# A change to a kernel

A Trainium2 kernel in raw Bass. Each change is traced through the code before it is run; then its result is given, and at the end why.

## The inputs

From the reference program:

~~~python
D_MODEL = 1024
BATCH = 1
SEQ = 512
DEPTH = 1
GRID_W = 64
CTX_LEN = 256
EPS = 1e-6
N_MOD = 6
SSD_EXPAND = 2
D_SSD = SSD_EXPAND * D_MODEL
SSD_HEADDIM = 64
SSD_HEADS = D_SSD // SSD_HEADDIM
SSD_GROUPS = 4
SSD_HPG = SSD_HEADS // SSD_GROUPS
SSD_STATE = 128
SSD_CONV = 3
SSD_CHUNK = 128
D_BC = SSD_GROUPS * SSD_STATE
D_XBC = D_SSD + 2 * D_BC
DT_MIN = 1e-3
DT_MAX = 1e-1
ATT_HEADS = 16
ATT_KV_HEADS = 4
ATT_GROUP = ATT_HEADS // ATT_KV_HEADS
ATT_HEADDIM = 64
WINDOW = 128
ATT_BLOCK = 128
D_Q = ATT_HEADS * ATT_HEADDIM
D_KV = ATT_KV_HEADS * ATT_HEADDIM
ROPE_BASE = 10000.0
D_FF = 2816
FFN_CONV = 3
N_BRANCH = 2
Z0 = 0
XBC0 = Z0 + D_SSD
DT0 = XBC0 + D_XBC
Q0 = DT0 + 2 * SSD_HEADS
K0 = Q0 + D_Q
V0 = K0 + D_KV
G0 = V0 + D_KV
D_IN = G0 + N_BRANCH * D_MODEL
DEPTH_2 = 4
N_MIXERS = 3
N_SGU_LAYERS = (DEPTH_2 + 2) // 3
N_RWKV_LAYERS = (DEPTH_2 + 1) // 3
N_MLA_LAYERS = DEPTH_2 // 3
RMS_EPS = 1e-6
SGU_WIDTH = 2 * D_MODEL
SGU_CHUNK = 128
SGU_GROUPS = 8
MLA_ROPE = 64
def setup_inputs(seed=0):
    out = dict(first_inputs(seed))
    for name, value in second_inputs(seed + 1).items():
        if name != "x":
            out[name + "_2"] = value
    return out
def setup_inputs(seed=0):
    import zlib
    import numpy as np
    out = dict(_drawn_inputs(seed))
    spreads = {}
    factors = {'ctx': 3.501,
     'b_mod': 4.769,
     'norm1_g': 3.985,
     'norm2_g': 3.273,
     'ssd_conv_b': 8.0,
     'ssd_d': 26.944,
     'ssd_norm_g': 6.044,
     'att_sink': 8.0,
     'ffn_conv_b': 8.0,
     'ctx_2': 4.617,
     'c_ctx_2': 2.815,
     'sgu_gain_2': 8.0,
     'sgu_b_s_2': 8.0,
     'rwkv_w_lora1_2': 4.47,
     'rwkv_w_lora2_2': 4.64,
     'rwkv_a0_2': 8.0,
     'rwkv_k_k_2': 8.0,
     'rwkv_k_a_2': 8.0,
     'rwkv_ln_gain_2': 8.0,
     'rwkv_ln_bias_2': 8.0,
     'mla_q_norm_2': 8.0,
     'mla_kv_norm_2': 8.0,
     'mla_w_uq_2': 3.778,
     'mla_qk_gain_q_2': 8.0,
     'mla_qk_gain_k_2': 8.0}
    for name, (base, spread) in spreads.items():
        noise = np.random.default_rng([zlib.crc32(name.encode()), seed]).standard_normal(out[name].shape)
        drawn = base * np.exp(spread * noise) if base else spread * noise
        out[name] = __import__('jax').numpy.asarray(drawn.astype(out[name].dtype))
    for name, factor in factors.items():
        out[name] = (out[name] * factor).astype(out[name].dtype)
    return out
~~~

## The kernel

This version passes the check below. Parts that the changes do not touch are left out, as marked.

~~~python
from contextlib import ExitStack
import concourse.bass as bass
import numpy as np
from concourse import mybir
from concourse.alu_op_type import AluOpType as ALU
F32 = mybir.dt.float32
ACT = mybir.ActivationFunctionType
AX = mybir.AxisListType
P = 128
D = 1024
KD = D // P
TL, TC = 512, 256
# ... lines 13 to 32 left out
CH = 64
BLK = 32
NBLK = 2 * T // CH
NC = T // CH
LORA = 64
MH, NOPE, ROPE, VD = 16, 128, 64, 128
# ... lines 39 to 59 left out
WSLOT = 5120
# ... lines 61 to 69 left out
A_HC = A_HL + KD * TL
A_W = A_HC + KD * TC
# ... lines 72 to 87 left out
        half, lo = f % 32, f % 32 < 16
# ... lines 89 to 116 left out
def prepare(inp):
    g = {n: np.asarray(v) for n, v in inp.items()}
    rows = lambda v: np.broadcast_to(v.reshape(1, -1), (P, v.size))
    half = lambda v: np.concatenate([v, v]).reshape(P, 1)
# ... lines 121 to 175 left out
def prepare2(g, a, ktile):
# ... lines 177 to 187 left out
    both = lambda w: tiles(np.concatenate([w[0], w[1]], 1))
# ... lines 189 to 200 left out
    both = lambda w: np.concatenate([w[0::2], w[1::2]], 3).reshape(MH // 2, P, -1)
    heads = np.zeros((MH, P, Mla.WORDS), np.float32)
# ... lines 203 to 209 left out
class Chip:
# ... lines 211 to 213 left out
        self.psum = ctx.enter_context(nc.psum_tensor("psum", [P, 8, 512], F32))
# ... lines 215 to 225 left out
    def sem(self, name):
        turn = self.n_stages % 2
        num = FIRST_SEM + turn * STAGE_SEMS + self.n_sems[turn]
        self.n_sems[turn] += 1
        assert self.n_sems[turn] <= STAGE_SEMS, name
        with self.nc.semaphore(name, num=num) as handle:
            return handle
# ... lines 233 to 235 left out
    def view(self, at, *shape):
        n = int(np.prod(shape))
        v = self.sbuf[:, at:at + n]
        if len(shape) == 2:
            v = v.rearrange("p (a b) -> p a b", b=shape[1])
        if len(shape) == 3:
            v = v.rearrange("p (a b c) -> p a b c", b=shape[1], c=shape[2])
        return v
    def bank(self, b, n=512, at=0):
        return self.psum[:, b, at:at + n]
# ... lines 246 to 263 left out
class Weights:
    def __init__(self, chip, name, n, words):
        self.chip, self.dram, self.n, self.words = chip, chip.dram[name], n, words
# ... lines 267 to 270 left out
    def view(self, u, *shape):
        return self.chip.view(A_W + self.slot(u) * WSLOT, *shape)
# ... lines 273 to 281 left out
    def landed(self, eng, i, u):
# ... lines 283 to 288 left out
    last = None
    for n, (w, x) in enumerate(pairs):
        last = nc.tensor.matmul(out, w, x, start=(n == 0), stop=(n == len(pairs) - 1))
# ... lines 292 to 300 left out
        self.chip, self.nc = chip, chip.nc
# ... lines 302 to 318 left out
        for at, name in ((A_VEC, "vec"), (A_CONST, "const"), (A_XL, "x_in"), (A_XC, "ctx1_in")):
# ... lines 320 to 356 left out
        self.rows = chip.view(A_WORK, n, 512)[0:2]
        self.cond_ready, self.copied, self.turned = (chip.sem(weights + s) for s in ("_cond", "_copied", "_turned"))
# ... lines 359 to 388 left out
class SideModulation:
# ... lines 390 to 395 left out
        self.chip, self.nc = chip, chip.nc
        self.slot = [chip.view(SIDE + b * D, D) for b in range(self.SLOTS)]
        self.rows = chip.view(SIDE + self.SLOTS * D, 3, D)
        self.banks = chip.psum[:, 6:8].rearrange("p b w -> p (b w)")
        self.sums = chip.view(A_SIDE, self.SLOTS, 2)
        self.out = chip.view(A_MOD1, 2 * KD + self.FIRST + self.LATER, 2)
        self.landed = [chip.lasting(f"side_landed{b}") for b in range(self.SLOTS)]
# ... lines 403 to 414 left out
    def plan(self, host, i, u):
# ... lines 416 to 424 left out
        before = len(steps[0]) if u == 1 else 0
        earlier = before if kinds[0] == kind else 0
# ... lines 427 to 429 left out
    def load(self, pool, host, i, u):
        for b, uses, block, kind in self.plan(host, i, u):
            src = self.chip.dram["w_side"][bass.ds(block, 1)].rearrange("o p k -> (o p) k")
# ... lines 433 to 451 left out
class Norm(Stage):
# ... lines 453 to 458 left out
        at = self.work
# ... lines 460 to 464 left out
    def scalar(self, act):
# ... lines 466 to 472 left out
        done = 0
# ... lines 474 to 479 left out
    def tensor(self, pe):
        done = 0
# ... lines 482 to 521 left out
        at = A_W + D
# ... lines 523 to 551 left out
            last = self.nc.tensor.transpose(self.dt_wide()[:, P * t:P * t + P], self.dt_raw[:, P * t:P * t + P], self.chip.const("ident"))
# ... lines 553 to 556 left out
        for first, to, n in ((0, 2, NT - 2), (NT - 2, 0, 2)):
# ... lines 558 to 653 left out
class SsdStates(Stage):
# ... lines 655 to 661 left out
        self.state = [chip.view(SSDW + d * D_SSD, 4, 512) for d in range(2)]
        self.weight = chip.view(A_SMALL, 32)
        self.decay = chip.view(A_SMALL + 32, 64)
# ... lines 665 to 701 left out
    def tensor(self, pe):
        t = self.nc.tensor
        ident = self.chip.const("ident")
# ... lines 705 to 749 left out
        self.state = [chip.view(SSDW + (1 + d) * D_SSD, D_SSD) for d in range(2)]
        at = SSDW + 3 * D_SSD
# ... lines 752 to 869 left out
            def out(q):
                dve.wait_ge(self.multiplied, 16 * i + 2 * q + 2)
                for m in range(2):
                    tile = 2 * q + m
                    last = v.scalar_tensor_tensor(self.xbc[:, tile, bass.ds(i * P + 2 * P, P)], self.chunk[:, tile],
                                                  c.vec("ssd_d", tile, 1), self.y_bank(q, m), ALU.mult, ALU.add)
                last.then_inc(self.evac, 1)
# ... lines 877 to 937 left out
class Attention(Stage):
# ... lines 939 to 943 left out
        at = ATT + KD * TL
# ... lines 945 to 948 left out
        self.mask = chip.view(at, 3 * P)
# ... lines 950 to 980 left out
    def tensor(self, pe):
# ... lines 982 to 1021 left out
        for g in range(KV):
# ... lines 1023 to 1026 left out
            for n in range(4):
# ... lines 1028 to 1040 left out
                done = sum([4, 5, 5, 4][:n])
# ... lines 1042 to 1059 left out
    def scalar(self, act):
# ... lines 1061 to 1080 left out
        for g in range(KV):
            context(g, 0, range(4))
            for n in range(4):
# ... lines 1084 to 1094 left out
                done = sum([4, 5, 5, 4][:n])
# ... lines 1096 to 1107 left out
    def vector(self, dve):
        v, c = self.nc.vector, self.chip
        dve.wait_ge(self.tables_in, 32)
        def rotate(g):
            for n in range(3):
                to = self.k[:, TC:T] if n == 0 else self.q[n - 1]
# ... lines 1114 to 1135 left out
        def out(g, n):
            dve.wait_ge(self.summed, 4 * g + n + 1)
            v.tensor_copy(self.y[:, 2 * g:2 * g + 2, P * n:P * n + P], c.bank(6, 2 * P).rearrange("p (m q) -> p m q", q=P)
                          ).then_inc(self.out, 1)
# ... lines 1140 to 1168 left out
        at = ATT + KD * TL
# ... lines 1170 to 1213 left out
    def __init__(self, chip, name, kt, y, gate, y_ctx=None, gate_ctx=None):
# ... lines 1215 to 1257 left out
        self.half = self.kt // 2
# ... lines 1259 to 1265 left out
        at = 0
# ... lines 1267 to 1344 left out
        at = FFN_G + KF * TL
# ... lines 1346 to 1364 left out
        S = StrassenResidual
# ... lines 1366 to 1388 left out
        a, S = self.nc.scalar, StrassenResidual
# ... lines 1390 to 1406 left out
        v, S = self.nc.vector, StrassenResidual
# ... lines 1408 to 1462 left out
def block1(chip, side):
# ... lines 1464 to 1466 left out
    part = lambda n, who: mod[:, 8 * n:8 * n + 8, who]
# ... lines 1468 to 1498 left out
        self.sums = chip.view(A_SMALL, 4, nt)
# ... lines 1500 to 1546 left out
        at = SGU_V + KG * T
# ... lines 1548 to 1554 left out
        self.sums = chip.view(A_SMALL, 4, nt)
# ... lines 1556 to 1656 left out
        at = SGU_V + KG * T
# ... lines 1658 to 1667 left out
        self.sums = chip.view(A_SMALL, 4, 4)
# ... lines 1669 to 1690 left out
        S = StrassenResidual
# ... lines 1692 to 1722 left out
        a, S = self.nc.scalar, StrassenResidual
# ... lines 1724 to 1742 left out
        v, S = self.nc.vector, StrassenResidual
# ... lines 1744 to 1799 left out
def sgu_layer(chip, layer, j, nt, side=None):
# ... lines 1801 to 1838 left out
class Mla(Stage):
    WORDS = 8 * NOPE + 6 * 2 * ROPE + 2 * 2 * VD
# ... lines 1841 to 1846 left out
        at = MLAW
# ... lines 1848 to 1881 left out
    def rows(self, h):
# ... lines 1883 to 1887 left out
    def words(self, h):
        tile = self.w.view(h % 2, self.WORDS)
        part = lambda a, k, m: tile[:, a:a + k * m].rearrange("p (k m) -> p k m", m=m)
# ... lines 1891 to 1893 left out
    def tensor(self, pe):
        t, c = self.nc.tensor, self.chip
        ones = c.const("ones")
        def queries(h):
# ... lines 1898 to 1998 left out
    def scalar(self, act):
        a, c = self.nc.scalar, self.chip
        act.dma_start(self.tables, c.dram["rope_mla"]).then_inc(self.tables_in, 16)
        def queries(h):
# ... lines 2003 to 2159 left out
    both = [(h_lat, TL, 0), (h_ctx, TC, TL)]
# ... lines 2161 to 2172 left out
TERMS = 5
BATCH = 4
BATCHES = NC // BATCH
# ... lines 2176 to 2188 left out
        at = RWKV
# ... lines 2190 to 2194 left out
        at = A_W + 2 * D
        self.a_sums = {n: chip.view(at + i * self.HALF * P, self.HALF, P) for i, n in enumerate(StrassenResidual.A_SUMS)}
        at = A_W + WSLOT + 2 * D
# ... lines 2198 to 2217 left out
    def bank(self, i):
        return self.chip.bank(i, self.WIDTH)
    def vector(self, dve):
        v, S = self.nc.vector, StrassenResidual
# ... lines 2222 to 2238 left out
        for h, at, n in self.parts:
# ... lines 2240 to 2244 left out
        for h, at, n in self.parts:
# ... lines 2246 to 2281 left out
        S = StrassenResidual
# ... lines 2283 to 2324 left out
        a, S = self.nc.scalar, StrassenResidual
# ... lines 2326 to 2366 left out
class RwkvTerms(Stage):
# ... lines 2368 to 2371 left out
        at = RWKV
        self.starts, self.strict, at = chip.view(at, T), chip.view(at + T, BLK), at + T + BLK
# ... lines 2374 to 2388 left out
        at = A_HL + TERMS * T
        self.rrk, self.products = row(0), row(1)
        at += 2 * T
        self.slice = [chip.view(at + u * 2 * P, 2, P) for u in range(2)]
        assert at + 4 * P <= A_W
        at = A_W + self.w.slot(0) * WSLOT + self.w.words
        self.blocks, at = chip.view(at, NBLK, BLK), at + NBLK * BLK
        self.inverse, self.inverse_t, at = *(chip.view(at + i * BLK * BLK, BLK * BLK)[0:4 * NBLK] for i in range(2)), at + 2 * BLK * BLK
        self.inverse_products = chip.view(at, BLK * BLK // 4)
        assert at + BLK * BLK // 4 <= A_W + self.w.slot(0) * WSLOT + WSLOT
        self.decays = chip.view(DECAYS, KD, 2, NC)
# ... lines 2400 to 2403 left out
        self.blocks_stored, self.first_terms, self.masks_in, self.inverse_stored = (
            chip.lasting("terms_" + n) for n in "blocks_stored first_terms masks_in inverse_stored".split())
# ... lines 2406 to 2419 left out
    def each(self, eng, first, step, last):
        first(0, 0, 0)
        for i in range(0, KD // 2 - 1):
            for u in range(2):
                step(2 * i + u, u, i, True)
        step(KD - 2, 0, KD // 2 - 1, False)
        last(KD - 1, 1, KD // 2 - 1)
    def sync(self, sp):
# ... lines 2428 to 2433 left out
        def store(m, u, i):
            to = d["terms"][3 * m:3 * m + 3]
            width = BATCH * TERMS * CH
            flat = [o.rearrange("p c n e -> p (c n e)").rearrange("p (b w) -> p b w", w=width) for o in self.out[u]]
# ... lines 2438 to 2449 left out
        sp.dma_start(self.chip.view(self.masks_at, len(SCAN_MASKS) * CH), d["scan_const"][:, T + BLK:]).then_inc(self.masks_in, 16)
        load(0, 0)
        load(1, 1)
        for m in range(KD):
            store(m, m % 2, m // 2)
            if m == 0:
                sp.wait_ge(self.blocks_stored, 2 * self.BLOCKS_STORED)
                sp.dma_start(self.inverse, d["blocks"][0]).then_inc(self.first_blocks, 16)
            if m == KD - 2:
                sp.wait_ge(self.stored[0], self.STORED * 2)
                sp.wait_ge(self.bonus_stored[0], 16 * (KD // 2))
                sp.dma_start(self.scan_terms[0], d["terms"][0].rearrange("p d w -> p (d w)")).then_inc(self.first_terms, 16)
                sp.wait_ge(self.first_inverse, 1)
                sp.dma_start(d["inverse"][0, 0], self.inverse).then_inc(self.inverse_stored, 16)
                sp.dma_start(d["inverse"][0, 1], self.inverse_t).then_inc(self.inverse_stored, 16)
    def store_blocks(self, sp, m):
        blocks = self.chip.dram["blocks"][m].rearrange("(q k) (i c) -> q i k c", q=4, c=BLK)
        for q in range(4):
            sp.dma_start(blocks[q], self.blocks[BLK * q:BLK * q + BLK]).then_inc(self.blocks_stored, 16)
    def gpsimd(self, pool):
        g = self.nc.gpsimd
        self.w.landed(pool, 0, 0)
        pool.sem_inc(self.directed, 2)
        lora2 = self.w.view(0, KD, 2 * P)
        def cut(m, u):
            g.tensor_copy(self.slice[u].rearrange("p q e -> p (q e)"), one(lora2, m)).then_inc(self.sliced, 1)
# ... lines 2476 to 2512 left out
        pool.wait_ge(self.inverse_stored, 32)
    def tensor(self, pe):
# ... lines 2515 to 2519 left out
        def lora(m, u):
            pe.wait_ge(self.sliced, m + 1)
            for q in range(2):
                for d in range(2):
# ... lines 2524 to 2527 left out
                    hs = slice(LORA * d, LORA * d + LORA)
                    halves(self.lora_bank(q, d), self.slice[u][hs, q], self.mids[hs, q]).then_inc(self.lora, 1)
        def norm(m):
            pe.wait_ge(self.squared, m + 1)
            pe.wait_ge(self.done, m + 1)
# ... lines 2533 to 2541 left out
        def blocks(m, u):
            pe.wait_ge(self.done, m + 2)
            pe.sem_inc(self.pe_waited, 1)
            for d, (row, col) in enumerate(((0, 2), (2, 0))):
                o = self.out[u][d]
                for c in range(NC):
                    for r in range(2):
                        for h in range(2):
                            hs, rows, cols = slice(CH * h, CH * h + CH), CH * h + BLK * r, BLK * (NC * d + c)
                            b = slice(BLK * r, BLK * r + BLK)
                            last = t.matmul(self.wide(3)[rows:rows + BLK, cols:cols + BLK], o[hs, c, row, b], o[hs, c, col, b], start=True, stop=True)
            last.then_inc(self.block_sums, 1)
        def step(m, u, i, more):
            first(m + 1, 1 - u, i)
            pe.wait_ge(self.activated, 4 * m + 7)
            pe.sem_inc(self.pe_waited, 1)
            blocks(m, u)
# ... lines 2559 to 2561 left out
    def scalar(self, act):
        a = self.nc.scalar
        for u in range(2):
            act.sem_inc(self.stored[u], self.STORED)
        a.activation(self.one_minus_ka, self.chip.vec("k_a"), ACT.Copy, scale=-1.0, bias=1.0)
        act.drain()
        def factors(m, u, i):
# ... lines 2569 to 2575 left out
            act.wait_ge(self.done, m + 1)
# ... lines 2577 to 2585 left out
        def terms(m, u, i):
            act.wait_ge(self.stored[u], self.STORED * i + self.STORED)
            by_chunk = lambda x: x.rearrange("p (c e) -> p c e", e=CH)
            for d in range(2):
# ... lines 2590 to 2595 left out
                a.activation(one(self.decays, m)[:, d], whole, ACT.Exp, scale=-LOG_DECAY).then_inc(self.exped, 1)
# ... lines 2597 to 2599 left out
        def step(m, u, i, more):
            terms(m, u, i)
            factors(m + 1, 1 - u, i + u)
        self.each(act, factors, step, terms)
    def vector(self, dve):
        v = self.nc.vector
        by_chunk = lambda x: x.rearrange("p (c e) -> p c e", e=CH)
        dve.sem_inc(self.done, 1)
# ... lines 2608 to 2627 left out
        def terms(m, u, i):
# ... lines 2629 to 2641 left out
            dve.drain().then_inc(self.done, 1)
        def blocks(m, u, i):
            dve.wait_ge(self.blocks_stored, self.BLOCKS_STORED * m + self.BLOCKS_STORED)
            dve.wait_ge(self.block_sums, m + 1)
            v.tensor_tensor(self.blocks, self.wide(3).rearrange("p (k c) -> p k c", c=BLK), across(self.strict, NBLK), ALU.mult
                            ).then_inc(self.blocks_out, 1)
        def step(m, u, i, more):
            terms(m, u, i)
            factors(m + 1, 1 - u, i + u)
            blocks(m, u, i)
        def last(m, u, i):
            terms(m, u, i)
            blocks(m, u, i)
        dve.sem_inc(self.blocks_out, 1)
        dve.sem_inc(self.blocks_stored, self.BLOCKS_STORED)
# ... lines 2657 to 2664 stand in the diff
        self.before = before
        self.masks_at = before.masks_at
        at = RWKV + T + BLK + 8 * T
        self.terms = before.scan_terms + [chip.view(at, 2 * BATCH * TERMS * CH)]
        at += 2 * BATCH * TERMS * CH
        single = lambda i: [chip.view(at + (2 * i + d) * BATCH * CH, BATCH, CH) for d in range(2)]
        self.qa, self.a = (single(i) for i in range(2))
        self.v = [single(i) for i in range(2, 2 + BATCHES)]
        at += (4 + 2 * BATCHES) * BATCH * CH
        double = lambda i: [chip.view(at + (2 * i + d) * BATCH * 2 * CH, BATCH, 2, CH) for d in range(2)]
        self.p_lg, self.mb_b, self.mg_g, self.w, self.nh_h = (double(i) for i in range(5))
        at += 10 * BATCH * 2 * CH
# ... lines 2677 to 2684 stand in the diff
        at += 2 * NBLK * CH
        row = lambda: chip.view(at, T)
        self.bonus, at = row(), at + T
        self.gate, at = row(), at + T
# ... lines 2689 to 2701 stand in the diff
        self.blocks_in = [chip.sem(f"scan_blocks_in{u}") for u in range(2)]
        self.inverse_in = [chip.sem(f"scan_inverse_in{u}") for u in range(2)]
        (self.sums, self.evacuated, self.copied, self.token_sums, self.tokens_out, self.z_sums, self.z_out, self.tt_sums, self.tt_out,
         self.w_sums, self.w_out, self.corrected, self.a_ready,
         self.state_ready, self.state_sums, self.y_sums, self.y_added, self.made) = (
# ... lines 2707 to 2712 stand in the diff
        make(0, 0, 0, None)
        for n in range(1, KD * BATCHES):
            make(n, n // BATCHES, n % BATCHES, (n - 1, (n - 1) // BATCHES, (n - 1) % BATCHES))
        alone(KD * BATCHES - 1, KD - 1, BATCHES - 1)
    CHUNK = ((0, 0), (4, 8), (8, 4))
    def source(self, pos, d):
        return self.terms[pos].rearrange("p (d c n e) -> p d c n e", d=2, n=TERMS, e=CH)[:, d]
    def of_pass(self, x, m, pos, d):
        first = NC * d + self.CHUNK[pos][d]
        return x[m % 2][:, first:first + BATCH]
    def bank(self, d, b):
        return self.chip.bank(3 * d + b)
    def slots(self, d, b, n):
        return self.chip.bank(3 * d + b, BATCH * n * CH).rearrange("p (c n e) -> p c n e", n=n, e=CH)
    def half(self, d, b, i):
        return self.chip.bank(3 * d + b, BATCH * CH, BATCH * CH * i).rearrange("p (c e) -> p c e", e=CH)
    def narrow(self, d, b):
        return self.chip.bank(3 * d + b, BATCH * BLK).rearrange("p (c e) -> p c e", e=BLK)
    def rows(self, h, half):
        return slice(CH * h + BLK * half, CH * h + BLK * half + BLK)
    def cols(self, half):
        return slice(BLK * half, BLK * half + BLK)
    def row(self, m):
        return self.chip.view(Y_RWKV, KD, T)[:, m]
    def row_half(self, i):
        return slice(T // 2 * i, T // 2 * i + T // 2)
# ... lines 2739 to 2762 stand in the diff
                sp.wait_ge(b4.inverse_stored, 32)
                sp.wait_ge(self.blank, 1)
            else:
                if m == 1:
                    sp.wait_ge(self.zeroed, 1)
                sp.wait_ge(self.inverse_ready, m)
                sp.dma_start(d["inverse"][m, 0], self.x[u]).then_inc(self.inverse_stored, 16)
                sp.dma_start(d["inverse"][m, 1], self.xt[u]).then_inc(self.inverse_stored, 16)
                sp.wait_ge(self.inverse_stored, 32 * m)
            back = [d["inverse"][m, i].rearrange("(q k) (i c) -> q i k c", q=4, c=BLK) for i in range(2)]
# ... lines 2773 to 2786 stand in the diff
        b4.store_blocks(sp, KD - 1)
        for u in range(2):
# ... lines 2789 to 2799 stand in the diff
        g = self.nc.gpsimd
        for u in range(2):
            pool.wait_ge(self.before.stored[u], self.before.STORED * (KD // 2) + self.before.STORED)
        g.memset(self.tt[1], 0.0)
        g.memset(self.y, 0.0)
        pool.drain().then_inc(self.zeroed, 1)
        products = self.chip.view(A_W + D + 2 * BLK * BLK, BLK * BLK)
# ... lines 2807 to 2819 left out
        for u in range(2):
            pool.wait_ge(self.before.bonus_stored[u], 16 * (KD // 2))
        output_load(0)
        for m in range(1, KD):
# ... lines 2824 to 2828 left out
            pool.drain().then_inc(self.inverse_ready, 1)
            if m >= 3:
                output(m - 3)
        for m in range(KD - 3, KD):
            output(m)
    def tensor(self, pe):
        t = self.nc.tensor
# ... lines 2836 to 2887 stand in the diff
                        rows = self.rows(h, d)
                        last = t.matmul(self.narrow(d, 1)[self.rows(h, 1 - d), s], self.lbt[d][rows, s], inverse[0][d][rows, s], start=True, stop=True)
                        if (s, h) == (BATCH - 1, 1):
                            last.then_inc(self.z_sums[d], 1)
            if past:
                step(*past, 2)
            for d in range(2):
                wait(self.z_out[d], n + 1)
                wait(self.copied[d], n + 1)
            for s in range(BATCH):
                for h in range(2):
                    for d in range(2):
                        rows = self.rows(h, 1 - d)
# ... lines 2901 to 2905 left out
            if m > 0 and pos == 2:
                variance(m - 1)
            if past:
                step(*past, 3)
            if m > 0 and pos == 1:
                wait(self.centred, m)
            if m > 0 and pos == 2:
                wait(self.rooted, m)
# ... lines 2914 to 2919 stand in the diff
                each(flat(self.slots(d, 2, 2)), lambda s: self.w[d][:, s, 1], flat(self.mb_b[d])).then_inc(self.corrected[d], 1)
                each(flat(self.slots(d, 0, 2)), lambda s: self.w[d][:, s, 0], flat(self.mb_b[d])).then_inc(self.corrected[d], 1)
        def sums(x):
            for i in range(2):
                last = t.matmul(self.row_sum(i), self.chip.const("pair_ones"), x[:, self.row_half(i)], start=True, stop=True)
            return last
        def mean(m):
            for d in range(2):
                wait(self.y_added[d], 3 * m + 4)
            sums(self.row(m)).then_inc(self.mean_sum, 1)
        def variance(m):
            wait(self.squared, m + 1)
            sums(self.squares).then_inc(self.var_sum, 1)
        def step(n, m, pos, s):
# ... lines 2934 to 2954 stand in the diff
    def scalar(self, act):
        a = self.nc.scalar
        copy = lambda to, of: a.activation(to, of, ACT.Copy)
        def make(n, m, pos, past):
            v = self.v[pos]
            for d in range(2):
                act.wait_ge(self.sums[d], 3 * n + 3)
                copy(self.p_lg[d][:, :, 0], self.half(d, 2, 0))
                copy(v[d], self.half(d, 2, 1)).then_inc(self.copied[d], 1)
            for d in range(2):
                act.wait_ge(self.token_sums[d], n + 1)
                copy(self.mb_b[d][:, :, 1], self.half(d, 0, 0))
                copy(self.mg_g[d][:, :, 1], self.half(d, 0, 1)).then_inc(self.tokens_out[d], 1)
# ... lines 2968 to 2970 left out
            for d in range(2):
                act.wait_ge(self.tt_sums[d], n + 1)
                for h in range(2):
                    rows = self.rows(h, d)
# ... lines 2975 to 2980 left out
            for d in range(2):
                act.wait_ge(self.w_sums[d], n + 1)
                copy(self.w[d], self.slots(d, 1, 2)).then_inc(self.w_out[d], 1)
# ... lines 2984 to 2995 left out
    def vector(self, dve):
        v = self.nc.vector
        add, mult, sub = ALU.add, ALU.mult, ALU.subtract
        v.memset(self.tt[0], 0.0)
        dve.drain().then_inc(self.blank, 1)
        dve.sem_inc(self.taken, 3)
        for d in range(2):
            dve.sem_inc(self.y_added[d], 1)
            dve.sem_inc(self.made[d], 1)
        dve.wait_ge(self.masks_in, 16)
        after, before = ("lo", "up"), ("up", "lo")
        def make(n, m, pos, past):
            if past:
                begin(*past)
# ... lines 3010 to 3024 stand in the diff
                dve.wait_ge(self.rooted, m)
                reciprocal(0)
            if m > 1 and pos == 0:
                reciprocal(1)
            if m > 1 and pos == 1:
                scale(m - 2)
            for d in range(2):
                x = self.source(pos, d)
                c1, c2 = self.slots(d, 0, 2), self.slots(d, 2, 2)
                dve.wait_ge(self.tokens_out[d], n + 1)
# ... lines 3035 to 3041 stand in the diff
            dve.sem_inc(self.taken, 1)
# ... lines 3043 to 3067 stand in the diff
            for i in range(2):
                half = y[:, self.row_half(i)]
                last = v.scalar_tensor_tensor(half, self.row_sum(i), -1.0 / RW, half, mult, add)
            last.then_inc(self.centred, 1)
# ... lines 3072 to 3075 left out
            y = self.row(m)
            dve.drain()
            v.tensor_tensor(y, y, self.inv, mult)
            dve.drain()
            v.tensor_scalar(y, y, self.chip.vec("ln_gain", m, 1), self.chip.vec("ln_bias", m, 1), mult, add).then_inc(self.scaled, 1)
# ... lines 3081 to 3088 stand in the diff
            reciprocal(0)
            reciprocal(1)
            scale(m)
        self.passes(make, alone)
def rwkv_layer(chip, layer):
    y = chip.view(Y_RWKV, KD, T)
    gate = modulated(chip, layer, 2)
    norm, features, terms = norm2(chip, layer, True), RwkvFeatures(chip), RwkvTerms(chip)
# ... lines 3097 to 3099 left out
def program(nc, dram, stages_of=None):
    with ExitStack() as ctx:
        chip = Chip(nc, dram, ctx)
        stages = (stages_of or all_stages)(chip)
        assert [stage.index for stage in stages] == list(range(len(stages)))
# ... lines 3105 to 3114 left out
        def _(sp):
            for stage in stages:
                stage.sync(sp)
                sp.sem_inc(chip.loads_issued, 1)
# ... lines 3119 to 3142 left out
def kernel(**inputs):
# ... lines 3144 to 3147 left out
    dram = {n: nc.dram_tensor(n, a.shape, F32, kind="ExternalInput").ap() for n, a in arrays.items()}
    for n, shape in SCRATCH.items():
        dram[n] = nc.dram_tensor(n, shape, F32, kind="Internal").ap()
    dram["out"] = nc.dram_tensor("out", (P, KD * TL), F32, kind="ExternalOutput").ap()
# ... lines 3152 to 3154 left out
~~~

## The check

Each version is built for the chip and then run in the instruction-level simulator with its race detector on. The run must end, and the outputs must be finite and agree with the reference within bounds. A version can fail by a data race, a semaphore race, a deadlock, NaN or inf, wrong values, a read of memory that it has not written, or a refusal by the build. The simulator fills memory that was never written with NaN and refuses most reads of bytes that still belong to an earlier tile. The race detector takes semaphore waits and drains, with what follows from them, as order. Queue order serves between TensorE's matmuls and transposes, except in the row-tile case below; on another engine it does not order a compute instruction's write after an earlier compute instruction's read, whatever the distance. It also counts as data races, when nothing orders them, two engines on one PSUM bank and 32-partition quadrant, reads included; two matmuls from different row tiles of one tiling mode into one bank and quadrant; and two Pool instructions in which different Q7 cores both read or both write the same 16 partitions, the cores being counted from each operand's start partition. A wait on an engine's compute instruction covers its earlier compute instructions. Most reads of SBUF or PSUM bytes last written under another tensor's name are refused, padding included.

## Change 1, to the kernel above

~~~diff
--- before.py
+++ after.py
@@ -2657,8 +2657,6 @@
         self.each(dve, factors, step, last)
 Y_RWKV = A_HL
 HEAD = [slice(CH * h, CH * h + CH) for h in range(2)]
-PARTS = 5
-LOAD = 2 * BATCH * TERMS * CH // PARTS
 class RwkvScan(Stage):
     def __init__(self, chip, before):
         super().__init__(chip)
@@ -2677,8 +2675,6 @@
         narrow = lambda i: [chip.view(at + (2 * i + d) * BATCH * BLK, BATCH, BLK) for d in range(2)]
         self.lbt, self.z = narrow(0), narrow(1)
         at += 4 * BATCH * BLK
-        self.state = [chip.view(at + 2 * d * CH, 2, CH) for d in range(2)]
-        at += 4 * CH
         self.t = [chip.view(at + u * NBLK * BLK, NBLK, BLK) for u in range(2)]
         at += 2 * NBLK * BLK
         self.tt = [chip.view(at + u * NBLK * CH, NBLK, CH) for u in range(2)]
@@ -2689,13 +2685,20 @@
         self.squares, at = row(), at + T
         self.inv, at = row(), at + T
         assert at <= self.masks_at, at
+        at = A_W + WSLOT + D + 2 * BLK * BLK
+        self.queries = [chip.view(at + b * BATCH * CH, BATCH, CH) for b in range(BATCHES)]
+        at += BATCHES * BATCH * CH
+        self.decays_turned, at = chip.view(at, KD, NC), at + KD * NC
+        self.state = [chip.view(at + d * 2 * BATCH * CH, 2 * BATCH, CH) for d in range(2)]
+        at += 4 * BATCH * CH
+        assert at <= A_W + 2 * WSLOT, at
         assert D + 2 * BLK * BLK <= WSLOT
         block = lambda u, i: chip.view(A_W + u * WSLOT + D + i * BLK * BLK, BLK * BLK)[0:4 * NBLK]
         self.x, self.xt = ([block(u, i) for u in range(2)] for i in range(2))
         self.y = chip.view(Y_RWKV, KD * NC, CH)
         self.decays = chip.view(DECAYS, KD * 2 * NC)
-        (self.zeroed, self.blank, self.landed, self.ready, self.taken, self.inverse_ready, self.inverse_stored) = (
-            chip.sem("scan_" + n) for n in "zeroed blank landed ready taken inverse_ready inverse_stored".split())
+        (self.zeroed, self.blank, landed0, landed1, self.taken, self.inverse_ready, self.inverse_stored) = (
+            chip.sem("scan_" + n) for n in "zeroed blank landed0 landed1 taken inverse_ready inverse_stored".split())
         self.masks_in = before.masks_in
         (self.mean_sum, self.centred, self.squared, self.var_sum, self.rooted, self.scaled, self.output_in) = (
             chip.sem("scan_" + n) for n in "mean_sum centred squared var_sum rooted scaled output_in".split())
@@ -2707,6 +2710,7 @@
             [chip.sem(f"scan{d}_{n}") for d in range(2)] for n in (
                 "sums evacuated copied token_sums tokens_out z_sums z_out tt_sums tt_out w_sums w_out corrected a_ready "
                 "state_ready state_sums y_sums y_added made").split())
+        self.landed = [landed0, landed1, chip.sem("scan_landed2")]
     def mask(self, name):
         return across(self.chip.view(self.masks_at + SCAN_MASKS.index(name) * CH, CH), BATCH)
     def passes(self, make, alone):
@@ -2739,24 +2743,29 @@
     def row_sum(self, i):
         return self.chip.bank(3 * i + 1, T // 2)
     def y_sum(self, s, d):
-        return self.chip.bank(6, CH, BATCH * CH * d + CH * self.step(s, d))
+        return self.chip.bank(6 + d, CH, CH * self.step(s, d))
     def new(self, s, d):
-        return self.chip.bank(7, CH, CH * d)
+        return self.chip.bank(6, CH, BATCH * CH + CH * d)
+    def state_at(self, n, s, d):
+        i = BATCH * n + s
+        return self.state[d][:, i % (2 * BATCH)]
     def step(self, s, d):
         return s if d == 0 else BATCH - 1 - s
     INVERSE_IN = 12 * 16
+    def landings(self, m, pos):
+        return 64 + 48 * m if pos == 0 else 48 * m + 48
     def sync(self, sp):
         d, b4 = self.chip.dram, self.before
         sp.wait_ge(self.chip.stage_done, 4 * self.index)
+        def turned(m, b):
+            q = d["terms"][3 * m + b, :, 1].rearrange("p (c n e) -> p c n e", n=TERMS, e=CH)[:, :, 1]
+            for h in range(2):
+                sp.dma_start(self.queries[b][HEAD[h]], q[HEAD[1 - h]]).then_inc(self.landed[b], 16)
         def terms(m, b):
             sp.wait_ge(self.taken, 3 * m + b + 1)
             sp.wait_ge(b4.stored[m % 2], b4.STORED * (m // 2) + 2 * b4.STORED)
-            src = d["terms"][3 * m + b].rearrange("p d w -> p (d w)")
-            for part in range(PARTS):
-                w = slice(part * LOAD, part * LOAD + LOAD)
-                sp.dma_start(self.terms[b][:, w], src[:, w]).then_inc(self.landed, 16)
-                sp.wait_ge(self.landed, (48 * m + 16 * b - 16) * PARTS + 16 * part + 16)
-            sp.sem_inc(self.ready, 1)
+            sp.dma_start(self.terms[b], d["terms"][3 * m + b].rearrange("p d w -> p (d w)")).then_inc(self.landed[b], 16)
+            turned(m, b)
         def inverse(m):
             u = m % 2
             if m == 0:
@@ -2773,14 +2782,18 @@
             for way in range(2):
                 chunks = slice(NC * way, NC * way + NC)
                 for q in range(4):
-                    to = slice(BLK * q, BLK * q + BLK)
+                    at = q ^ 2 * way
+                    to = slice(BLK * at, BLK * at + BLK)
                     if q % 2 == way:
                         sp.dma_start(self.t[u][to, chunks], back[way][q, :, chunks]).then_inc(self.inverse_in[u], 16)
                     sp.dma_start(self.tt[u][to, chunks, self.cols(q % 2)], back[1 - way][q, :, chunks]).then_inc(self.inverse_in[u], 16)
         def blocks(m):
             sp.wait_ge(b4.blocks_stored, b4.BLOCKS_STORED * m + 2 * b4.BLOCKS_STORED)
             sp.dma_start(self.x[m % 2], d["blocks"][m]).then_inc(self.blocks_in[m % 2], 16)
+        for h in range(2):
+            sp.dma_start(self.decays_turned[HEAD[h]], b4.decays[HEAD[1 - h], :, 1]).then_inc(self.landed[0], 16)
         inverse(0)
+        turned(0, 0)
         for u in range(2):
             sp.wait_ge(b4.bonus_stored[u], 16 * (KD // 2))
         terms(0, 1)
@@ -2789,11 +2802,12 @@
             sp.wait_ge(b4.stored[u], b4.STORED * (KD // 2) + b4.STORED)
         blocks(1)
         terms(0, 2)
+        blocks(2)
         for m in range(1, KD):
-            if m + 1 < KD:
-                blocks(m + 1)
             terms(m, 0)
             inverse(m)
+            if m + 2 < KD:
+                blocks(m + 2)
             terms(m, 1)
             terms(m, 2)
     def gpsimd(self, pool):
@@ -2836,52 +2850,56 @@
         wait = pe.wait_ge
         wait(self.masks_in, 16)
         ident = self.chip.view(self.masks_at + SCAN_MASKS.index("ident64") * CH, CH)
-        def heads(out, lhs, rhs, start=True, stop=True):
-            for hs in HEAD:
-                last = t.matmul(out[hs], lhs[hs], rhs[hs], start=start, stop=stop)
+        def heads(out, lhs, rhs, turned=0, start=True, stop=True):
+            for h in range(2):
+                rows = HEAD[h]
+                last = t.matmul(out[HEAD[h ^ turned]], lhs[rows], rhs[rows], start=start, stop=stop)
             return last
         def each(out, lhs, rhs):
             for s in range(BATCH):
                 last = heads(out(s), lhs(s), rhs(s))
             return last
+        def corners(out, lhs, rhs, done=None):
+            for s in range(BATCH):
+                last = [heads(out(d)(s), lhs(d)(s), rhs(d)(s), turned=d) for d in range(2)]
+            if done is not None:
+                for d in range(2):
+                    last[d].then_inc(done[d], 1)
         flat = lambda x: lambda s: x[:, s].rearrange("p n e -> p (n e)")
         at = lambda x: lambda s: x[:, s]
-        id64 = lambda s: ident
+        id64 = lambda d: lambda s: ident
         def make(n, m, pos, past):
             if n == 0:
                 wait(self.before.first_terms, 16)
             else:
-                wait(self.ready, n)
+                wait(self.landed[pos], self.landings(m, pos))
+            x = [self.source(pos, d) for d in range(2)]
+            term = lambda i: lambda d: lambda s: x[d][:, s, i]
+            half = lambda b, i: lambda d: at(self.half(d, b, i))
+            pq = lambda d: lambda s: x[d][:, s, 0:2].rearrange("p n e -> p (n e)")
+            if past:
+                for d in range(2):
+                    wait(self.w_out[d], n)
+            corners(half(1, 0), term(0), term(3))
+            corners(half(1, 1), term(3), term(1), self.sums)
             for d in range(2):
-                x = self.source(pos, d)
-                term = lambda i: lambda s: x[:, s, i]
-                if past:
-                    wait(self.w_out[d], n)
-                each(at(self.half(d, 1, 0)), term(0), term(3))
-                each(at(self.half(d, 1, 1)), term(3), term(1)).then_inc(self.sums[d], 1)
-            for d in range(2):
-                x = self.source(pos, d)
-                pq = lambda s: x[:, s, 0:2].rearrange("p n e -> p (n e)")
-                term = lambda i: lambda s: x[:, s, i]
                 wait(self.made[d], n + 1)
-                each(flat(self.slots(d, 0, 2)), term(2), pq).then_inc(self.sums[d], 1)
-                each(at(self.half(d, 2, 0)), term(0), id64)
-                each(at(self.half(d, 2, 1)), term(4), id64).then_inc(self.sums[d], 1)
+            corners(lambda d: flat(self.slots(d, 0, 2)), term(2), pq, self.sums)
+            corners(half(2, 0), term(0), id64)
+            corners(half(2, 1), term(4), id64, self.sums)
             if past:
                 step(*past, 0)
             for d in range(2):
-                x = self.source(pos, d)
-                term = lambda i: lambda s: x[:, s, i]
-                wait(self.evacuated[d], 2 * n + 2)
-                each(at(self.half(d, 0, 0)), term(2), id64)
-                each(at(self.half(d, 0, 1)), term(3), id64).then_inc(self.token_sums[d], 1)
+                wait(self.evacuated[d], 3 * n + 2)
+            corners(half(0, 0), term(2), id64)
+            corners(half(0, 1), term(3), id64, self.token_sums)
             if past:
                 step(*past, 1)
             if pos == 0:
                 wait(self.inverse_in[m % 2], self.INVERSE_IN * (m // 2) + self.INVERSE_IN)
             inverse = [[self.of_pass(x, m, pos, d) for d in range(2)] for x in (self.t, self.tt)]
             for d in range(2):
-                wait(self.evacuated[d], 2 * n + 1)
+                wait(self.evacuated[d], 3 * n + 3)
             for s in range(BATCH):
                 for h in range(2):
                     for d in range(2):
@@ -2914,6 +2932,8 @@
             for d in range(2):
                 wait(self.tt_out[d], n + 1)
                 each(flat(self.slots(d, 1, 2)), at(inverse[1][d]), flat(self.p_lg[d])).then_inc(self.w_sums[d], 1)
+            if past:
+                outputs(*past)
             for d in range(2):
                 wait(self.tokens_out[d], n + 1)
                 wait(self.w_out[d], n + 1)
@@ -2934,21 +2954,31 @@
             v = self.v[pos]
             if s == 0:
                 for d in range(2):
-                    wait(self.y_added[d], n + 1)
                     wait(self.a_ready[d], 2 * n + 2)
             for d in range(2):
                 wait(self.state_ready[d], 13 * m + 4 * pos + s + 1)
             for d in range(2):
                 c = self.step(s, d)
                 heads(self.new(s, d), self.nh_h[d][:, c, 1], v[d][:, c], stop=False)
-                heads(self.new(s, d), self.a[d][:, c], self.state[d][:, s % 2], start=False).then_inc(self.state_sums[d], 1)
+                heads(self.new(s, d), self.a[d][:, c], self.state_at(n, s, d), start=False).then_inc(self.state_sums[d], 1)
+        def outputs(n, m, pos):
+            v = self.v[pos]
             for d in range(2):
-                c = self.step(s, d)
-                heads(self.y_sum(s, d), v[d][:, c], self.nh_h[d][:, c, 0], stop=False)
-                heads(self.y_sum(s, d), self.state[d][:, s % 2], self.qa[d][:, c], start=False).then_inc(self.y_sums[d], 1)
+                wait(self.y_added[d], n + 1)
+                wait(self.state_ready[d], 13 * m + 4 * pos + BATCH + 1)
+            for s in range(BATCH):
+                for d in range(2):
+                    c = self.step(s, d)
+                    heads(self.y_sum(s, d), v[d][:, c], self.nh_h[d][:, c, 0], turned=d, stop=False)
+                for d in range(2):
+                    c = self.step(s, d)
+                    last = heads(self.y_sum(s, d), self.state_at(n, s, d), self.qa[d][:, c], turned=d, start=False)
+                    if s + 1 == BATCH:
+                        last.then_inc(self.y_sums[d], 1)
         def alone(*past):
             for s in range(BATCH):
                 step(*past, s)
+            outputs(*past)
             mean(KD - 1)
             variance(KD - 1)
         self.passes(make, alone)
@@ -3010,15 +3040,20 @@
             for d in range(2):
                 dve.wait_ge(self.sums[d], 3 * n + 1)
                 v.tensor_tensor(self.p_lg[d][:, :, 1], self.half(d, 1, 0), self.mask(after[d]), mult)
-                v.tensor_tensor(self.mg_g[d][:, :, 0], self.half(d, 1, 1), self.mask(before[d] + "_diag"), mult)
             for d in range(2):
                 dve.wait_ge(self.sums[d], 3 * n + 2)
                 lbt = self.slots(d, 0, 2)
                 v.tensor_scalar(self.lbt[d], lbt[:, :, 0, self.cols(1 - d)], -1.0, None, mult).then_inc(self.evacuated[d], 1)
                 v.tensor_tensor(self.mb_b[d][:, :, 0], lbt[:, :, 1], self.mask(before[d] + "_diag"), mult).then_inc(self.evacuated[d], 1)
-            for s in range(BATCH):
+            if past:
+                step(*past, 0)
+            for d in range(2):
+                v.tensor_tensor(self.mg_g[d][:, :, 0], self.half(d, 1, 1), self.mask(before[d] + "_diag"), mult).then_inc(self.evacuated[d], 1)
+            for s in range(1, BATCH):
                 if past:
                     step(*past, s)
+                if s == 1 and n > 1:
+                    add_outputs(n - 2, (n - 2) // BATCHES, (n - 2) % BATCHES)
                 if s == 2 and m > 0 and pos == 1:
                     centre(m - 1)
             if m > 0 and pos == 2:
@@ -3035,7 +3070,9 @@
                 dve.wait_ge(self.corrected[d], 2 * n + 1)
                 v.tensor_tensor(self.nh_h[d], self.mg_g[d], c2, sub).then_inc(self.a_ready[d], 1)
                 dve.wait_ge(self.corrected[d], 2 * n + 2)
-                v.tensor_tensor(self.qa[d], x[:, :, 1], c1[:, :, 0], sub)
+                if d == 1:
+                    dve.wait_ge(self.landed[pos], self.landings(m, pos))
+                v.tensor_tensor(self.qa[d], x[:, :, 1] if d == 0 else self.queries[pos], c1[:, :, 0], sub)
                 v.tensor_tensor(self.a[d], self.mask("ident64"), c1[:, :, 1], sub)
                 dve.drain().then_inc(self.a_ready[d], 1)
                 dve.sem_inc(self.made[d], 1)
@@ -3043,25 +3080,26 @@
         def begin(n, m, pos):
             if pos == 0:
                 for d in range(2):
-                    v.memset(self.state[d][:, 0], 0.0)
+                    v.memset(self.state_at(n, 0, d), 0.0)
                     dve.drain().then_inc(self.state_ready[d], 1)
         def step(n, m, pos, s):
             dve.drain()
             for d in range(2):
                 dve.wait_ge(self.state_sums[d], 4 * n + s + 1)
             for d in range(2):
-                at = m * (2 * NC) + NC * d + self.step(s, d) + self.CHUNK[pos][d]
-                v.tensor_scalar(self.state[d][:, 1 - s % 2], self.new(s, d), self.decays[:, at:at + 1], None, mult
+                at = self.step(s, d) + self.CHUNK[pos][d]
+                decay = (self.before.decays[:, m, 0] if d == 0 else self.decays_turned[:, m])[:, at:at + 1]
+                v.tensor_scalar(self.state_at(n, s + 1, d), self.new(s, d), decay, None, mult
                                 ).then_inc(self.state_ready[d], 1)
-            if s + 1 == BATCH:
-                if n == 0:
-                    dve.wait_ge(self.zeroed, 1)
-                for d in range(2):
-                    dve.wait_ge(self.y_sums[d], 4 * n + 4)
-                for d in range(2):
-                    y = self.y[:, m * NC + self.CHUNK[pos][d]:m * NC + self.CHUNK[pos][d] + BATCH]
-                    v.tensor_tensor(y, y, self.chip.bank(6, BATCH * CH, BATCH * CH * d).rearrange("p (c e) -> p c e", e=CH), add).then_inc(self.y_added[d], 1)
-                    dve.drain()
+        def add_outputs(n, m, pos):
+            if n == 0:
+                dve.wait_ge(self.zeroed, 1)
+            for d in range(2):
+                dve.wait_ge(self.y_sums[d], n + 1)
+            for d in range(2):
+                y = self.y[:, m * NC + self.CHUNK[pos][d]:m * NC + self.CHUNK[pos][d] + BATCH]
+                v.tensor_tensor(y, y, self.chip.bank(6 + d, BATCH * CH).rearrange("p (c e) -> p c e", e=CH), add).then_inc(self.y_added[d], 1)
+                dve.drain()
         def centre(m):
             y = self.row(m)
             dve.wait_ge(self.mean_sum, m + 1)
@@ -3081,8 +3119,10 @@
         def alone(n, m, pos):
             begin(n, m, pos)
             reciprocal(1)
+            add_outputs(n - 1, m, pos - 1)
             for s in range(BATCH):
                 step(n, m, pos, s)
+            add_outputs(n, m, pos)
             centre(m)
             scale(m - 1)
             dve.wait_ge(self.rooted, m + 1)
~~~

### Trace

1. The diff, hunk by hunk.
- `PARTS`, `LOAD` go.
- `self.state` leaves the RWKV area and becomes a ring of 8 slots per direction in weight slot 1, next to new `queries` and `decays_turned`.
- `landed`, `ready` become `landed[0..2]`, one per position.
- `y_sum` moves to bank `6 + d`, columns 0..255; `new` moves to bank 6, columns 256..383.
- Sync: one DMA per `terms`, two head-swapped DMAs in `turned`, two for `decays_turned`; inverse rows use `q ^ 2 * way`; `blocks` is issued earlier.
- Tensor: `corners` writes direction 1 to the swapped head half; `evacuated` counts 3 per trip; `outputs` is split from `step`.
- Vector: the `mg_g` product moves and increments `evacuated`; `qa[1]` reads `queries`; `add_outputs` is split off.

2. Constants: D = 1024, BLK = 32, CH = 64, BATCH = 4, KD = 8, and `T // CH` with TL + TC = 768 gives NC = 12, BATCHES = 3, NBLK = 24.

3. Space in slot 1. The start is D + 2·1024 = 3072 words into the slot. `queries` takes 768, `decays_turned` 96, `state` 1024. The sum is 4960 words, 19840 bytes of 20480, so the assert holds. Pool's `products` starts at `A_W + D + 2 * BLK * BLK` in slot 0 and ends at 4096, apart from this range. The `output_load` destination is left out. The semaphore count rises by one; `STAGE_SEMS` is left out.

4. `landed` counts. For position 0, trip m = 0: two decay DMAs and `turned(0, 0)` give 64, equal to `landings(0, 0)`. Each `terms` adds 16 + 32 = 48: m = 1 gives 112, m = 7 gives 400, matching 64 + 48m. Positions 1 and 2 give 48m + 48. Can a later group fill an earlier wait? `terms(m, b)` waits `taken >= 3m + b + 1`; `taken` starts at 3 and gains 1 per vector `make`, so `terms(1, 0)` needs make 0 finished, and that make holds `dve.wait_ge(self.landed[pos], self.landings(m, pos))`. The PE wait of trip n precedes `corrected`, which the same make waits on. Each group is fully waited before the next is issued.

5. `decays_turned` source. `b4.decays` is written by ScalarE in RwkvTerms; `sp.wait_ge(self.chip.stage_done, 4 * self.index)` precedes the DMA. The access `[HEAD, :, 1]` has runs of 12 contiguous words. Its first read is vector `step(0, 0, 0, 0)` in make 1, after make 0's wait for 64 on `landed[0]`, which includes both DMAs.

6. `turned(0, 0)` reads DRAM `terms[0]`. It follows `inverse(0)`, which waits `b4.inverse_stored` 32; those DMAs were issued by the same sequencer after `sp.wait_ge(self.stored[0], self.STORED * 2)`. The stores of m = 0 have landed. `queries[b]` is rewritten only after `taken`, which follows the `dve.drain()` behind the `qa` read.

7. `blocks(2)` writes `x[0]`. For m = 0 `inverse` stores nothing from `x[0]`. For m ≥ 1, `blocks(m + 2)` follows `inverse(m)`, whose `sp.wait_ge(self.inverse_stored, 32 * m)` covers both stores of `x[u]`, and `inverse_ready` covers Pool's use. `blocks(2)` waits `blocks_stored` up to a count already required of RwkvTerms. Whether `x[0]` overlaps `b4.inverse` depends on `self.w.words`, left out; the wait on `b4.inverse_stored` precedes it in any case. `blocks_in[0]` gets `blocks(2)` first and `blocks(4)` only after `inverse_ready` 2.

8. `evacuated` order per trip and direction: `lbt` gives 3n + 1, `mb_b` 3n + 2, `mg_g` 3n + 3. PE waits 3n + 2 before overwriting bank 3d, and 3n + 3 before `narrow(d, 1)` overwrites bank 3d + 1, which the moved `mg_g` reads. Vector `step(*past, 0)` sits before `mg_g` and needs `state_sums` from PE `step(*past, 0)`, issued before that wait. No cycle forms.

9. Row tiles in `corners`. For d = 0, head h reads rows 64h and writes partitions 64h of bank b; for d = 1 it writes partitions 64(h ^ 1) of bank 3 + b. Each bank half always gets one row tile within these calls. Later `each` calls into bank 4 use the unturned tile; between them stand `evacuated` or `tt_out` waits. `sums[d]` is attached to the last matmul of each direction, and matmuls complete in order by the Trainium skill, TensorE page.

10. Bank 6 now holds both `new` (columns 256..383) and `y_sum(s, 0)` (columns 0..255). The Trainium skill, PSUM page, says disjoint columns of one bank and quadrant still collide across engines. PE write in `outputs` against the vector read of `new`: `outputs` waits `state_ready >= 13m + 4pos + 5`, which is the memset plus four steps for n = 0, the last read. Closed. Vector read in `add_outputs(n - 2)` against PE `step` writes: in vector make n the order is step 1, `add_outputs`, step 2.

11. Trip n = 2, past = (1, 0, 1). Vector `step(.., 1)` waits `state_sums` 6, reads `new`, and raises `state_ready[d]` to 7 (memset 1, trip 0 four, trip 1 two). PE `step(*past, 2)` waits `state_ready >= 0 + 4 + 2 + 1 = 7`, now met, and writes `heads(self.new(s, d), ...)` into bank 6, all four quadrants. Before it PE waits only `inverse_in` and `evacuated` 9, raised by `mg_g` before vector step 1. Meanwhile vector runs `add_outputs(0, 0, 0)`: it waits `zeroed` and `y_sums` 1, then reads `self.chip.bank(6 + d, BATCH * CH)`, bank 6 for d = 0, on 128 partitions. The change removed `wait(self.y_added[d], n + 1)` from `step`, and it applied at s = 0 only. The remaining `y_added` wait is in `outputs`, later in PE order. `mean` waits `y_added` 3m + 4, and its call place is left out; it concerns m > 0 and n = 2 has m = 0, where the printed guards `m > 0` exclude it. In the other direction, the read waits on no increment from PE step 2; vector waits `state_sums` 7 only afterwards. A TensorE write and a VectorE read of bank 6 stand unordered.

12. Accumulation bits. `outputs` opens d = 0 in bank 6 and d = 1 in bank 7, each group closing before the next start in its bank and quadrants. `new` groups are closed when `outputs` starts. The bits hold.

13. State ring. Trip n reads slots 4n..4n + 3 mod 8; step writes up to 4n + 4. `outputs(n)` runs in PE make n + 1, before PE step of trip n + 1, whose step 3 first rewrites slot 4n. The `begin` memset at 4n follows vector's own write there; `a_ready` drains lie between. `y_added` counts: `outputs(n)` needs n + 1, given by `add_outputs(n - 1)` in vector make n + 1 at s = 1, before anything that waits on that `outputs`. In `alone`, `add_outputs(22)` precedes vector step 0 while PE `step(23, 0)` waits only `a_ready` and `state_ready`: a second unordered pair on bank 6.

14. Weighing. Counts, space and DMA waits close. The bank 6 pair at n = 2 is unordered on every schedule and recurs each trip, so the race detector should report a PSUM bank conflict there before any value check. Unseen `STAGE_SEMS` is the only earlier risk. The forecast is a data race.

Verdict before the run: it fails with a data race (chance of passing: 5 in 100).

### Result

The version failed with a data race.

~~~text
PsumBankConflict: PSUM bank conflict (core 0): PE WRITE(psum) and the earlier DVE READ(psum) both use PSUM bank 6, partitions 0-31, and nothing orders them: the earlier instruction is DVE instruction #3020 and engine PE is only synchronized with DVE instructions through #3019.
Prior Instruction I-29115 : DVE TensorTensor wait:S[scan1_y_sums]>=1 out=[dt.float32@sbuf_set+8642:[[53200, 128], [1, 256]]] in=[dt.float32@sbuf_set+8642:[[53200, 128], [1, 256]], dt.float32@psum_set+3072:[[4096, 128], [1, 256]]] op=AluOpType.add  update:S[scan0_y_added]++1
Current Instruction I-9699 :  PE Matmult wait:S[scan1_state_ready]>=7 out=[dt.float32@psum_set+3328:[[4096, 64], [1, 64]]] in=[dt.float32@sbuf_set+37730:[[53200, 64], [1, 64]], dt.float32@sbuf_set+43042:[[53200, 64], [1, 64]]] start_tensor_calc=True stop_tensor_calc=False tile_size=(64, 64) tile_position=(0, 0) 
~~~

## Trying a fix

Step 11 found this pair. DVE #3020 is `add_outputs(0, 0, 0)`, reading 256 columns of bank 6 and raising `scan0_y_added`. The PE matmult waiting `scan1_state_ready` >= 7 is `step(1, 0, 1, 2)` writing `new`. Step 13's pair in `alone` needs the same order.

~~~diff
--- before.py
+++ after.py
@@ -2956,4 +2956,6 @@
                 for d in range(2):
                     wait(self.a_ready[d], 2 * n + 2)
+            if s == 2:
+                wait(self.y_added[0], n + 1)
             for d in range(2):
                 wait(self.state_ready[d], 13 * m + 4 * pos + s + 1)
@@ -3120,7 +3122,8 @@
             begin(n, m, pos)
             reciprocal(1)
-            add_outputs(n - 1, m, pos - 1)
             for s in range(BATCH):
                 step(n, m, pos, s)
+                if s == 1:
+                    add_outputs(n - 1, m, pos - 1)
             add_outputs(n, m, pos)
             centre(m)
~~~

PE steps 0 and 1 precede the read through `state_sums`; step 2 now waits for the read through `y_added[0]` >= n + 1. That count is the initial 1 plus n calls, reached after vector step 1, so no cycle forms; trip 0 passes on the initial 1. `alone` gets the same order, with count 24. The remaining risk is a second fault behind the first, in left-out lines or in the values of the turned heads. Chance of passing: 82 in 100.

The patched version passed the check.

The run confirms that the wait at `s == 2`, with the moved call in `alone`, satisfies the check; the patched version was not run on a chip. It cures the fault and keeps the change's layout. PE step 2 gives up its overlap with the bank 6 read, and in `alone` that read now comes after vector step 1. The hunk in `alone` was not tested by itself. The printed lines show no further place to mend.

## Why change 1 failed

The check counts two engines on one PSUM bank and quadrant as a race when nothing orders them, and the Trainium skill, PSUM page, gives the matching rule: semaphore-guard PSUM by bank × quadrant. The earlier kernel was protected twice: `new` stood in bank 7, away from `y_sum`, and PE `step` waited on `y_added` at `s == 0`.

A chip can be harmed (not run) when the two accesses meet in time: the PSUM page reports that such an overlap, even on disjoint columns, raises `PSUM_COLLISION` and mostly gives the reader wrong data.

The trace in hindsight. Step 11 decided it. One detail of step 11 is false: the wait on `inverse_in` stands under `if pos == 0`, and make 2 has pos = 2, so PE does not wait on it there; the conclusion is unchanged. The second pair, in step 13, was not reached by the failing run. The patched version orders it: `add_outputs(22)` now follows vector step 1, and PE step 2 waits on `y_added`.

Steps 3, 7 and 11 rested on left-out lines: the `output_load` destination, `STAGE_SEMS`, `self.w.words` and the call of `mean`. The build accepted the semaphore count. The patch touches neither the space layout nor the sync lines, and its pass settles the doubts of steps 3 and 7 for the simulator only; for step 11 the message itself shows that no `mean` wait ordered the pair.

To carry over. When a change puts two PSUM regions into one bank, or moves a VectorE or ScalarE access to one between steps of a matmul chain, find for every matmul into the same bank and quadrant what orders it against that access. Disjoint columns in one bank and quadrant give no protection.
